# A change to a kernel

A Trainium2 kernel in raw Bass. Each change is traced through the code before it is run; then its result is given, and at the end why.

## The inputs

From the reference program:

~~~python
D_MODEL = 1024
BATCH = 1
SEQ = 512
DEPTH = 1
CTX_LEN = 256
GRID_W = 64
D_MIX = D_MODEL
HEAD_DIM = 64
ATT_HEADS = 8
ATT_KV_HEADS = 2
GQA_GROUP = ATT_HEADS // ATT_KV_HEADS
D_ATT = ATT_HEADS * HEAD_DIM
D_ATT_KV = ATT_KV_HEADS * HEAD_DIM
ATT_SCALE = HEAD_DIM ** -0.5
ROPE_THETA = 10000.0
ROPE_PAIRS = HEAD_DIM // 4
Q_BLOCK = 128
RWKV_HEADS = 8
RWKV_HEAD = 64
D_RWKV = RWKV_HEADS * RWKV_HEAD
D_DECAY_LORA = 64
D_AAA_LORA = 64
D_GATE_LORA = 128
D_RWKV_IN = 3 * D_RWKV + D_DECAY_LORA + D_AAA_LORA + D_GATE_LORA
D_IN = D_ATT + 2 * D_ATT_KV + D_RWKV_IN
ATT_CUTS = (D_ATT, D_ATT + D_ATT_KV, D_ATT + 2 * D_ATT_KV)
RWKV_CUTS = (D_RWKV, 2 * D_RWKV, 3 * D_RWKV, 3 * D_RWKV + D_DECAY_LORA,
             3 * D_RWKV + D_DECAY_LORA + D_AAA_LORA)
N_EXPERTS = 16
CAPACITY_FACTOR = 2
D_EXPERT = D_MODEL
N_MOD = 6
LN_EPS = 1e-5
RMS_EPS = 1e-6
GN_EPS = 64e-5
L2_EPS = 1e-12
ALPHA = (2.0 * DEPTH) ** 0.25
BETA = (8.0 * DEPTH) ** -0.25
DEPTH_2 = 2
N_HEADS_DIL = 6
def setup_inputs(seed=0):
    out = dict(first_inputs(seed))
    for name, value in second_inputs(seed + 1).items():
        if name != "x":
            out[name + "_2"] = value
    return out
def setup_inputs(seed=0):
    import zlib
    import numpy as np
    out = dict(_drawn_inputs(seed))
    spreads = {}
    factors = {'q_gain': 8.0,
     'k_gain': 8.0,
     'decay_up': 8.0,
     'lnx_g': 4.031,
     'lnx_b': 8.0,
     'diff_subln_gain_2': 4.851}
    for name, (base, spread) in spreads.items():
        noise = np.random.default_rng([zlib.crc32(name.encode()), seed]).standard_normal(out[name].shape)
        drawn = base * np.exp(spread * noise) if base else spread * noise
        out[name] = __import__('jax').numpy.asarray(drawn.astype(out[name].dtype))
    for name, factor in factors.items():
        out[name] = (out[name] * factor).astype(out[name].dtype)
    return out
~~~

## The kernel

This version passes the check below. Parts that the changes do not touch are left out, as marked.

~~~python
from contextlib import ExitStack
import math
import numpy as np
import concourse.bass as bass
from concourse import mybir
F32 = mybir.dt.float32
F32R = mybir.dt.float32r
ALU = mybir.AluOpType
ACT = mybir.ActivationFunctionType
AX = mybir.AxisListType
P = 128
D = 1024
KD = D // P
T, TC = 512, 256
# ... lines 15 to 17 left out
HD = 64
NH, NKV = 8, 2
NE, CAP = 16, 64
# ... lines 21 to 26 left out
SLOT = 4096
RING = 4
# ... lines 29 to 51 left out
        same = (c // (2 * n)) == (k // (2 * n))
# ... lines 53 to 85 left out
        self.name, self.engine, self.sem, self.marks = name, engine, sem, marks
# ... lines 87 to 96 left out
def build(nc, a, out, known, final, upto, debug):
    ctx = ExitStack()
    marks = Marks(known, final)
    with ctx:
# ... lines 101 to 116 left out
        banks = ctx.enter_context(nc.psum_tensor("banks", [P, 8, 512], F32))
# ... lines 118 to 123 left out
        def region(off, *shape):
            n = int(np.prod(shape))
            if off < RING_WORDS:
                assert off + n <= RING_WORDS, (off, shape)
                return shaped(ring[:, off:off + n], shape)
            assert off + n <= ARENA, (off, shape)
            return shaped(arena[:, off - RING_WORDS:off - RING_WORDS + n], shape)
# ... lines 131 to 153 left out
        V, S, TE, G = nc.vector, nc.scalar, nc.tensor, nc.gpsimd
        views = {"final_x": None}
        def program(l_):
            me = l_
            n_loads, smalls, stages = [0], {}, []
# ... lines 159 to 198 left out
            def small(key, pairs, after=None, when=()):
                smalls[key] = (small_in[len(smalls)], 16 * len(pairs))
                if me.name == "sp":
                    for k in when:
                        me.wait_ge(*past(*k))
                    if after:
                        for e in ("pe", "act", "dve", "pool"):
                            me.wait_ge(*past("end", after, e))
                    for dst, src in pairs:
                        me.engine.dma_start(dst, src).then_inc(smalls[key][0], 16)
# ... lines 209 to 236 left out
            def products(name, groups, act_extra=None, dve_extra=None, pool_fn=None, units=(), depth=2, fence=True, before=None, presplit=0, begun=None):
# ... lines 238 to 241 left out
                def f_pe(l):
                    for i, g in enumerate(groups):
                        if g is None:
                            continue
                        if i >= 8:
                            l.wait_ge(*past(name, "read", i - 8 if groups[i - 8] else i - 16))
# ... lines 248 to 252 left out
                        for k in g.get("have", ()):
                            l.wait_ge(*smalls[k])
# ... lines 255 to 308 left out
            def copy_out(dst, view=lambda b: b):
                def read(l, bank):
# ... lines 311 to 331 left out
            def norm_stage(name, src, dst, tiles, need, affine=None, into=None):
# ... lines 333 to 336 left out
                def f_dve(l):
                    for k in need:
                        l.wait_ge(*smalls[k])
# ... lines 340 to 378 left out
            rows = m.take(P)
# ... lines 380 to 419 left out
            class Mods:
# ... lines 421 to 430 left out
                def rows(self, l, i, bank=None):
# ... lines 432 to 439 left out
                    l.did(ins.then_inc(l.sem, 1), self.name, "rows", i)
# ... lines 441 to 465 left out
                def partial(self, l, i, bank=None):
                    l.wait_ge(*past(self.name, "rows", i))
# ... lines 468 to 491 left out
            def transpose_groups(src, dst_of, n_tiles, tile0, nk, col=None, width=P):
                gs = []
                for k in range(nk):
                    def read(l, bank, k=k):
# ... lines 496 to 571 left out
            for j in range(NRW):
                u, hi, lo, n = unit(768 + j * P, P)
                for t0, t1, o in ((0, T, 1), (T, NALL, 3)):
                    def read(l, bank, j=j, t0=t0, t1=t1, o=o):
# ... lines 576 to 600 left out
            def h_pe(l):
                l.wait_ge(*smalls["cols"])
                l.wait_ge(*past("end", "norm1", "dve"))
                l.did(TE.transpose(banks[:, 0, 0:34], rows[0:34, :], ident[0:34, 0:34]).then_inc(l.sem, 1), "h", "cols")
# ... lines 605 to 648 left out
                for t in range(NT):
                    l.wait_ge(*past("h", "read", 0, t))
# ... lines 651 to 655 left out
            def h_act(l):
                def of(dst, k, v, at_):
                    return S.activation(dst, v, ACT.Identity, bias=modcol[:, k, at_:at_ + 1], scale=modcol[:, 8 + k, at_:at_ + 1])
                def read(u, t):
# ... lines 660 to 714 left out
            def attention(name, pairs, width, score, val, dst, scale, bufs, bias=None, lam=None, need=(), mid=None, pool_fn=None,
# ... lines 716 to 765 left out
                            l.did(ins.then_inc(l.sem, 1), name, "S", 2 * k + v)
                def first_scores(l):
                    for k in need:
                        l.wait_ge(*smalls[k])
# ... lines 770 to 866 left out
                                                         op0=ALU.mult, op1=ALU.add).then_inc(l.sem, 1), name, "P", u)
                        else:
                            l.did(V.tensor_scalar(p1, p1, c[:, 4:5], None, ALU.mult).then_inc(l.sem, 1), name, "P", u)
# ... lines 870 to 909 left out
                def out_(l, k):
                    p, t = steps[k]
                    if t == NT - 1:
                        l.wait_ge(*past(name, "pv", k))
                        for to, rows in dst(pairs[p]):
                            l.did(S.activation(to, banks[rows, 7, :], ACT.Copy).then_inc(l.sem, 1), name, "out", p)
# ... lines 916 to 928 left out
                        l.did(S.activation(p1, p1, ACT.Copy, scale=cs(u)[:, 4:5]).then_inc(l.sem, 1), name, "N", u)
# ... lines 930 to 938 left out
                                               banks[:, tb_of[k, g][0], 0:m * P], ACT.Copy).then_inc(l.sem, 1), name, "T", k, g)
# ... lines 940 to 974 left out
            def part_two():
# ... lines 976 to 994 left out
                def qk_dve(l):
# ... lines 996 to 1007 left out
                    l.did(V.tensor_scalar(rms[:, 1, :], rms[:, 0, :], 1.0 / HD, RMS_EPS, ALU.mult, ALU.add).then_inc(l.sem, 1), "qk_var")
# ... lines 1009 to 1011 left out
                    for t in range(NT):
                        v = heads10(qkv[:, t, 0:640])
                        l.did(V.tensor_tensor(v, v, rms[:, 0, 10 * t:10 * t + 10].unsqueeze(2).to_broadcast([P, 10, HD]), ALU.mult).then_inc(l.sem, 1))
                    for t in range(NTC):
                        v = heads10(kvc[:, t, 0:128])
                        l.did(V.tensor_tensor(v, v, rms[:, 0, 40 + 2 * t:42 + 2 * t].unsqueeze(2).to_broadcast([P, 2, HD]), ALU.mult).then_inc(l.sem, 1))
                    l.wait_ge(*l.own())
                    l.wait_ge(*smalls["qk"])
                    for t in range(NT):
                        l.did(V.tensor_tensor(heads10(qkv[:, t, 0:512]), heads10(qkv[:, t, 0:512]),
                                              gain2[:, 0:HD].unsqueeze(1).to_broadcast([P, NH, HD]), ALU.mult).then_inc(l.sem, 1))
                        l.did(V.tensor_tensor(heads10(qkv[:, t, 512:640]), heads10(qkv[:, t, 512:640]),
                                              gain2[:, HD:2 * HD].unsqueeze(1).to_broadcast([P, NKV, HD]), ALU.mult).then_inc(l.sem, 1))
                    for t in range(NTC):
                        l.did(V.tensor_tensor(heads10(kvc[:, t, 0:128]), heads10(kvc[:, t, 0:128]),
                                              gain2[:, HD:2 * HD].unsqueeze(1).to_broadcast([P, NKV, HD]), ALU.mult).then_inc(l.sem, 1))
# ... lines 1028 to 1047 left out
                def qk_pe(l):
                    l.wait_ge(*smalls["qk"])
# ... lines 1050 to 1058 left out
                def turn_qk(first_scores):
# ... lines 1060 to 1086 left out
                    def f_act(l):
                        l.wait_ge(*past(qt, "k_made", 1))
                        l.did(S.activation(kT[:, T:NALL], banks[:, 1, 0:NALL - T], ACT.Copy).then_inc(l.sem, 1), qt, "k", 1)
                        for p in (1, 3):
                            l.wait_ge(*past(qt, "q_made", p))
                            l.did(S.activation(qT[:, p, :], banks[:, q_bank[p], :], ACT.Copy, scale=HD ** -0.5).then_inc(l.sem, 1), qt, "q", p)
                    def f_dve(l):
                        l.wait_ge(*past(qt, "k_made", 0))
                        l.did(V.tensor_copy(kT[:, 0:T], banks[:, 0, :]).then_inc(l.sem, 1), qt, "k", 0)
                        for p in (0, 2):
                            l.wait_ge(*past(qt, "q_made", p))
                            l.did(V.tensor_scalar(qT[:, p, :], banks[:, q_bank[p], :], HD ** -0.5, None, ALU.mult).then_inc(l.sem, 1), qt, "q", p)
# ... lines 1099 to 1114 left out
                def after_rows(pool_fn):
                    def f(l):
                        l.wait_ge(*past(md, "rows", last))
# ... lines 1118 to 1136 left out
            def part_three():
# ... lines 1138 to 1155 left out
                half = low.take(16)
# ... lines 1157 to 1196 left out
                halfk, halfa = half[:, 0:4], half[:, 8:16]
# ... lines 1198 to 1203 left out
                tok = lambda n, d: slice(order[d][n] * P, order[d][n] * P + P)
                halves64 = (slice(0, 64), slice(64, P))
                quad = lambda b: slice(32 * b, 32 * b + 32)
                small("rwkv", [(masks, a["k_gram"].rearrange("d p n -> p d n")),
# ... lines 1208 to 1217 left out
                def keys_pool(l):
                    l.did(G.tensor_scalar(half, cols[:, 18:34], 0.5, None, ALU.mult).then_inc(l.sem, 1), "half")
# ... lines 1220 to 1319 left out
                ctxs = slice(T, NALL)
                x_bank = (4, 5, 6, 7)
                def tail_in(l):
                    l.wait_ge(*smalls["rwkv"])
# ... lines 1324 to 1383 left out
                def tail_act(l):
                    l.wait_ge(*past("half"))
# ... lines 1386 to 1429 left out
                small("gate", [(gup, a["gate_up"][0]), (lg, a["lnx_g"].to_broadcast([P, 512])),
                               (lb, a["lnx_b"].to_broadcast([P, 512]))], when=last_keys)
                small("w_out_att", [(wo_att, wo[:, 0:4, :])])
# ... lines 1433 to 1435 left out
                small("ln1_first", [(g1, a["ln1_g"].to_broadcast([P, D])), (b1, a["ln1_b"].to_broadcast([P, D])),
                                    (x1[:, 2, :], xrow(2))], when=[(f"rk{NTA - 1}", "RA1", 0), (f"rk{NTA - 1}", "RA1", 1)])
                small("w_out_rw", [(wo_rw, wo[:, 4:KD, :])], when=[(f"seq{NTA - 2}", "Y_made", 1)])
                small("ln1_tile1", [(x1[:, 1, :], xrow(1))], when=[("fixed", 1), ("fixed", 2)])
# ... lines 1440 to 1445 left out
                heads8 = lambda ap: ap.rearrange("p (h n) -> p h n", n=HD)
                over8 = lambda ap: ap.unsqueeze(2).to_broadcast([P, 8, HD])
                gn = "group_norm"
                def gate_pe(l, t):
                    if t >= 2:
                        l.wait_ge(*past("gtm", t - 2))
                    else:
                        l.wait_ge(*smalls["gate"])
# ... lines 1454 to 1458 left out
                def fixed_pool(l, t):
                    l.did(G.tensor_tensor(heads8(fixed[:, t, :]), vt(t).rearrange("p q (x c) -> p (q x) c", x=2), over8(bonus[:, t, :]),
                                          ALU.mult).then_inc(l.sem, 1), "fixed", t)
                    l.wait_ge(*smalls["gate"])
# ... lines 1463 to 1470 left out
                def mean_dve(l, t):
# ... lines 1472 to 1474 left out
                    l.did(V.tensor_scalar(mu8[:, t, :], mu8[:, t, :], 1.0 / HD, None, ALU.mult).then_inc(l.sem, 1))
# ... lines 1476 to 1483 left out
                def var_dve(l, t):
# ... lines 1485 to 1487 left out
                    l.did(V.tensor_scalar(va8[:, t, :], va8[:, t, :], 1.0 / HD, GN_EPS, ALU.mult, ALU.add).then_inc(l.sem, 1), gn, "var", t)
# ... lines 1489 to 1506 left out
                js = lambda q: slice((q % 4) * P, (q % 4 + 1) * P)
                of32 = lambda bank: bank[:, 0:256].rearrange("p (g n) -> p g n", n=32)
                def step(n):
# ... lines 1510 to 1513 left out
                    def step_pe(l):
# ... lines 1515 to 1566 left out
                        def pair_p(d):
                            l.wait_ge(*past(co, "XT", 4, d))
                            l.wait_ge(*past(co, "Amf", d, 1))
                            for g in range(8 * d, 8 * d + 8):
                                for b in range(2):
                                    f, s_ = first(d, b), second(d, b)
                                    ins = TE.matmul(cols_of(lower(d), g)[quad(f)], Amf[quad(s_), d, g % 8, of_amf(d, quad(f))],
                                                    XTp[quad(s_), g, :], start=True, stop=True, tile_position=(32 * s_, 32 * f))
                            l.did(ins.then_inc(l.sem, 1), co, "P1_made", 5, d)
                        def pair_x(d):
                            l.wait_ge(*past(co, "P1", 5, d))
                            for g in range(8 * d, 8 * d + 8):
                                for b in range(2):
                                    f, s_ = first(d, b), second(d, b)
# ... lines 1581 to 1583 left out
                                    if b == d:
                                        ins = TE.matmul(cols_of(upper(d), g)[quad(s_)], p1, Xp[quad(f), g, :], start=True, stop=True,
                                                        tile_position=(32 * f, 32 * s_))
# ... lines 1587 to 1715 left out
                        if not more:
                            l.wait_ge(*smalls["w_out_att"])
# ... lines 1718 to 1746 left out
                    def step_act(l):
# ... lines 1748 to 1767 left out
                        def joined(d):
                            f, s_ = first(d, d), second(d, d)
                            l.wait_ge(*past(co, "X_made", 5, d))
                            l.did(S.activation(shaped(X64a, (8, 64))[quad(s_), :, 32 * (f % 2):32 * (f % 2) + 32], of32(upper(d))[quad(s_)],
# ... lines 1772 to 1778 left out
                        def keys(d):
# ... lines 1780 to 1814 left out
                        if more:
# ... lines 1816 to 1818 left out
                            else:
                                over_act(l, slice(0, T), past(ro, "max", 3), "over")
# ... lines 1821 to 1850 left out
                        if more:
                            keys(0)
                            keys(1)
                        else:
                            last.update(w_out=w_out, u_out=u_out)
                    def step_dve(l):
# ... lines 1857 to 1883 left out
                        def pairs(d):
                            l.wait_ge(*past(co, "X_made", 5, d))
                            for b in range(2):
                                f, s_ = first(d, b), second(d, b)
                                l.did(V.tensor_copy(XTf[quad(f), 8 * d:8 * d + 8, quad(s_)], of32(upper(d))[quad(f)]).then_inc(l.sem, 1),
# ... lines 1889 to 1957 left out
                        if n == 0:
                            vtm_copy(l, 2)
                            vtm_copy(l, 3)
                            kkn_scaled(l, slice(0, T), past(ro, "over"))
# ... lines 1962 to 2054 left out
            def part_four():
# ... lines 2056 to 2068 left out
                small("ln1", [(x1[:, 0, :], a["x"][0][0:P, :]), (x1[:, 3, :], a["x"][0][3 * P:T, :]),
                              (rw.rearrange("p (b j) e -> p b (j e)", j=2), a["router_w"][0].rearrange("(b p j) e -> p b (j e)", p=P, j=2)), (slots, a["k_slots"])],
                      when=[(seq, "Y_made", 1), ("group_norm", "terms", 0)])
# ... lines 2072 to 2091 left out
                def out_pe(l):
# ... lines 2093 to 2133 left out
                    l.wait_ge(*smalls["w_out_rw"])
# ... lines 2135 to 2144 left out
                    l.wait_ge(*smalls["ln1"])
# ... lines 2146 to 2230 left out
                def out_pool(l):
                    l.wait_ge(*smalls["ln1"])
# ... lines 2233 to 2237 left out
                def out_dve(l):
# ... lines 2239 to 2247 left out
                    def first_norm(t):
                        for hf in range(2):
                            v = slice(hf * 512, hf * 512 + 512)
# ... lines 2251 to 2271 left out
                    l.wait_ge(*smalls["ln1_first"])
                    l.wait_ge(*smalls["ln1_tile1"])
# ... lines 2274 to 2282 left out
                    l.wait_ge(*smalls["ln1"])
# ... lines 2284 to 2318 left out
                    for h, (e0, n) in enumerate(((0, 4), (4, 4), (8, 8))):
                        eh = slice(e0, e0 + n)
# ... lines 2321 to 2353 left out
                for q in range(PAIRS + 1):
# ... lines 2355 to 2359 left out
                    if q == 4:
                        small("ln2", [(g2, a["ln2_g"].to_broadcast([P, D])), (b2, a["ln2_b"].to_broadcast([P, D]))])
# ... lines 2362 to 2364 left out
                def ex_pe(l):
                    def gather(i):
                        k, part = i % 8, i // 8
                        cols, bank = ((slice(0, 256), banks[:, k, 0:256]), (slice(256, 512), banks[:, 4 + k % 4, 0:256]),
                                      (slice(512, 1024), banks[:, last_home[k], :]))[part]
# ... lines 2370 to 2443 left out
                    def scatter(q, part):
                        l.wait_ge(*past(ex, "y_lo", q))
                        for i in range(4 * part, 4 * part + 4):
# ... lines 2447 to 2449 left out
                            bank, ts, v = banks[:, 4 + i % 4, :], slice(t * P, (t + 1) * P), slice(hf * 512, (hf + 1) * 512)
# ... lines 2451 to 2455 left out
                    def scatter_end(q, i):
                        t, hf = i // 2, i % 2
                        ts, v = slice(t * P, (t + 1) * P), slice(hf * 512, (hf + 1) * 512)
# ... lines 2459 to 2466 left out
                    def end():
# ... lines 2468 to 2481 left out
                        l.wait_ge(*smalls["open"])
# ... lines 2483 to 2547 left out
                def ex_act(l):
# ... lines 2549 to 2565 left out
                    def down(q):
# ... lines 2567 to 2573 left out
                        for hf in range(2 if q < PAIRS - 1 else 0):
                            v = slice(hf * 512, (hf + 1) * 512)
# ... lines 2576 to 2587 left out
                def ex_dve(l):
                    def gated(q):
                        for hf in range(2):
                            v = slice(hf * 512, (hf + 1) * 512)
# ... lines 2592 to 2597 left out
                    def upped(q):
                        for hf in range(2):
                            v = slice(hf * 512, (hf + 1) * 512)
# ... lines 2601 to 2605 left out
                    def out(q):
# ... lines 2607 to 2611 left out
                        for hf in range(2):
                            v = slice(hf * 512, (hf + 1) * 512)
# ... lines 2614 to 2618 left out
                        for hf in range(2):
                            v = slice(hf * 512, (hf + 1) * 512)
# ... lines 2621 to 2623 left out
                    def added(q):
                        for i in range(8):
                            t, v = i // 2, slice(i % 2 * 512, (i % 2 + 1) * 512)
# ... lines 2627 to 2638 left out
                    for q in range(1, PAIRS + 1):
                        if 2 <= q < PAIRS:
                            added(q - 2)
                        if q == 1:
# ... lines 2643 to 2655 left out
                            for e in range(2):
                                hs = slice(64 * e, 64 * e + 64)
# ... lines 2658 to 2670 left out
            def part_five():
# ... lines 2672 to 2691 left out
                small("open", [(first_gain, gains[0, 0, :].unsqueeze(0).to_broadcast([P, D])),
                               (grows[0:96, :], gains.rearrange("l n (k p) -> (l n k) p", p=P)),
                               (grows[96:98, 0:64], a["diff_subln_gain_2"]), (grows[96:98, 64:128], a["diff_subln_gain_2"])],
                      when=[("experts", "up", NE // 2 - 1, 1)])
                small("second", [(ones2, a["k_ones2"]), (sbk, a["k_sb"]),
                                 (lamp, a["diff_lambda_2"].rearrange("l a n -> (l a n)").unsqueeze(0).to_broadcast([P, 256]))],
                      when=[("freed", "down", NE // 2 - 1, 1, e) for e in range(2)])
                lam_init = [0.8 - 0.6 * math.exp(-0.3 * l) for l in range(2)]
                lv = lam[:, 0:4].rearrange("p (l a) -> p l a", l=2)
                def lam_sums(l):
                    l.wait_ge(*smalls["second"])
# ... lines 2703 to 2705 left out
                def lam_exp(l):
                    if l is act:
                        l.wait_ge(*smalls["second"])
# ... lines 2709 to 2729 left out
                def gain_rows(key, mine, following, after):
                    row_of = lambda at_: gains[at_[0], at_[1], :].unsqueeze(0).to_broadcast([P, D])
                    small(key, [(dst, row_of(at_)) for dst, at_ in ((grow, mine), (gnext, following)) if at_], after=after)
# ... lines 2733 to 2739 left out
                def between(name, coef, key, last=False, done=None, ahead=None):
# ... lines 2741 to 2785 left out
                    def f_dve(l):
# ... lines 2787 to 2800 left out
                        def evac(t):
                            for hf in range(2):
                                l.wait_ge(*past(name, "hi", t, hf))
                                ks, ts = slice(4 * hf, 4 * hf + 4), slice(t * P, (t + 1) * P)
                                l.did(V.tensor_tensor(hT_lo[:, ks, ts], four(banks[:, 2 * t + hf, :]), hT_hi[:, ks, ts],
                                                      ALU.subtract).then_inc(l.sem, 1), name, "lo", t)
                        l.wait_ge(*smalls[key])
# ... lines 2808 to 2840 left out
                def opening(ahead):
# ... lines 2842 to 2897 left out
                    def f_dve(l):
# ... lines 2899 to 2921 left out
                        def evac(t):
                            for hf in range(2):
                                l.wait_ge(*past(name, "hi", t, hf))
                                ks, ts = slice(4 * hf, 4 * hf + 4), slice(t * P, (t + 1) * P)
                                l.did(V.tensor_tensor(hT_lo[:, ks, ts], four(banks[:, 2 * t + hf, :]), hT_hi[:, ks, ts],
                                                      ALU.subtract).then_inc(l.sem, 1), name, "lo", t)
                        l.wait_ge(*smalls["ln2"])
                        l.wait_ge(*smalls["open"])
# ... lines 2930 to 2953 left out
                def ffn(l_, f_, early, behind, hooks=None):
# ... lines 2955 to 2977 left out
                    for f in range(2):
# ... lines 2979 to 2982 left out
                        def read(l, bank, f=f):
# ... lines 2984 to 2987 left out
                        for j in range(2):
                            gs.append({"by": "dve" if j else "act", "read": read_up if j else read, "loads": [n], "unit": f,
# ... lines 2990 to 3025 left out
                    low, top = slice(0, T // 2), slice(T // 2, T)
# ... lines 3027 to 3153 left out
                    for s_ in range((NF + 3) // 4):
                        m_ = min(4, NF - 4 * s_)
                        n_loads[0] = n0 + 4 * (s_ + 2) if s_ % 2 else n0 + 4 * (s_ + 1) + 1
                        downs.append(stream(wd.rearrange("(f p) n -> p f n", p=P)[:, 4 * s_:4 * s_ + m_, :], (m_, D)))
                        if s_ == 1:
# ... lines 3159 to 3161 left out
                    for u in range(pairs):
# ... lines 3163 to 3165 left out
                        fs = slice(2 * u, 2 * u + 2)
# ... lines 3167 to 3172 left out
                    def s_pe(l):
                        l.wait_ge(*past(sx, "whole_lo"))
                        for f in range(2):
                            l.wait_ge(*past(nm, "read", f))
# ... lines 3177 to 3183 left out
                        for v in range(1, NU):
                            for p in (1, 5, 7, 6, 2, 3, 4) if v > 1 else (1, 7, 6, 5, 2, 3, 4):
                                name, k0, (b_hi, b_lo), o = PRODUCTS[p]
                                if v == 2 and p in (7, 6):
                                    l.wait_ge(*past(nm, "read", o))
# ... lines 3189 to 3201 left out
                                for k in range(4):
                                    TE.matmul(out_, a_hi[:, k0 + k, :], b_hi[:, k, :], start=(k == 0 and p not in FREE_BANK), stop=False,
                                              skip_group_check=True)
                                    TE.matmul(out_, a_hi[:, k0 + k, :], b_lo[:, k, :], start=False, stop=False, skip_group_check=True)
                                    ins = TE.matmul(out_, a_lo[:, k0 + k, :], b_hi[:, k, :], start=False, stop=(k == 3), skip_group_check=True)
                                l.did(ins.then_inc(l.sem, 1), sx, "P", p, v)
# ... lines 3208 to 3210 left out
                    def s_act(l):
# ... lines 3212 to 3242 left out
                        l.wait_ge(*past(nm, "read", 3))
# ... lines 3244 to 3303 left out
                    def down_pe(l):
                        def tile(u, t):
                            _, w_lo, w_hi, n = w_units[u]
                            for c in range(2):
                                f, ts = 2 * u + c, slice(t * P, (t + 1) * P)
                                for hf in range(2):
                                    ns = slice(hf * 512, (hf + 1) * 512)
# ... lines 3311 to 3343 left out
                def mixer(l_, early, behind):
                    nm = f"mix{l_}"
                    m5 = Stack(body)
                    qk = m5.take(16, T)
# ... lines 3348 to 3385 left out
                    for c0 in [c for c0, _ in unit_cols for c in ((0, P) if c0 == 0 else (c0,))]:
                        n = chunk_of[c0][0]
                        u, lo, hi = unit_of[c0]
                        if c0 in fm:
                            i = fm[c0]
                            hi, lo = (ap[:, :, 0:P] for ap in (hi, lo))
                            def read(l, bank, i=i):
                                if 10 <= i < 13:
                                    if l is act:
                                        l.did(S.activation(qk[:, i, :], bank, ACT.Copy, scale=HD ** -0.5).then_inc(l.sem, 1))
                                    else:
                                        l.did(V.tensor_scalar(qk[:, i, :], bank, HD ** -0.5, None, ALU.mult).then_inc(l.sem, 1))
                                else:
                                    copy_out(qk[:, i, :])(l, bank)
                            gs.append({"key": ("qk", i), "loads": n, "read": read, "unit": u, "cost": 1.0,
                                       "mms": three(lambda b: b, [((hi[:, k, :], lo[:, k, :]), (hT_hi[:, k, :], hT_lo[:, k, :]))
                                                                  for k in range(KD)])})
                        else:
                            width, v0 = tm[c0]
                            for t in range(NT):
                                ts = slice(t * P, (t + 1) * P)
                                gs.append({"key": ("v", v0, t), "loads": n, "unit": u, "cost": {384: 0.757, 256: 0.509}[width],
                                           "read": copy_out(vt[:, t, v0:v0 + width], lambda b, width=width: b[:, 0:width]),
# ... lines 3409 to 3412 left out
                    group_of = {g["key"]: i for i, g in enumerate(gs)}
# ... lines 3414 to 3419 left out
                    small(nm + "bias", [(b_dil[i], a["k_bias"][i, :, 0:T]) for i in range(6)], after=f"mid{l_}a")
                    b_dif = region(rest_end, 4, T)
                    small(nm + "bias2", [(b_dif, a["k_bias"][6:10, :, 0:T].rearrange("h p n -> p h n"))], when=[(nm, "used", 2)])
# ... lines 3423 to 3428 left out
                    half = lambda h: HD * (h % 2)
                    rows_of = lambda h: slice(half(h), half(h) + HD)
# ... lines 3431 to 3435 left out
                    sb_at = ws[0][0][0] % RING * SLOT
                    dil_sb = [region(sb_at + i * T, T) for i in range(6)]
                    dif_sb = [region(at_, 2, T) for at_ in (y_at_, y_at_ + D, sb_at + 3 * D, sb_at, sb_at + D, sb_at + 2 * D)]
# ... lines 3439 to 3452 left out
                    def bias_of(u):
                        c = slice(384 - P * tile_of(u), T)
# ... lines 3455 to 3469 left out
                    for k, (kd, p, t) in enumerate(steps):
                        if t == 0:
                            must[k - 1] = max(group_of["qk", i] for i in ((p, 3 + p) if kd == "dil" else (6 + p, 8 + p)))
                        if p == 0:
                            must[k + 2] = max(must.get(k + 2, 0), group_of["v", 0 if kd == "dil" else 384, t])
# ... lines 3475 to 3537 left out
                    def group_out(l, i):
                        l.wait_ge(*past(nm, "made", i))
                        gs[i]["read"](l, banks[:, bank_of(i), :])
                        l.name_last(nm, "read", i)
# ... lines 3542 to 3549 left out
                    def part_of_group(l, i, j0, j1):
                        g = gs[i]
                        if j0 == 0:
# ... lines 3553 to 3557 left out
                            if i >= OPEN and bank_free[i] is not None:
                                l.wait_ge(*past(nm, "read", bank_free[i]))
# ... lines 3560 to 3572 left out
                    def w_pe(l):
# ... lines 3574 to 3576 left out
                        def scores(k):
                            kd, p, t = steps[k]
                            if t == 0:
                                for i in (p, 3 + p) if kd == "dil" else (6 + p, 8 + p):
                                    l.wait_ge(*past(nm, "read", group_of["qk", i]))
                            for v in range(2):
                                u = 2 * k + v
                                if u < 2:
                                    l.wait_ge(*past(nm, "read", u))
                                elif u == 2 * DIL:
                                    l.wait_ge(*past(nm, "biased", 2 * DIL - 1))
                                    for i in in_scores:
                                        l.wait_ge(*past(nm, "read", i))
                                else:
                                    l.wait_ge(*past(nm, "biased", u - 2))
                            for v in range(2):
                                h, u = head(2 * k + v), 2 * k + v
                                if kd == "dil":
                                    ins = TE.matmul(scored(u), qk[rows_of(h), p, t * P:(t + 1) * P], qk[rows_of(h), 3 + p, 0:width(t)],
                                                    start=True, stop=True)
                                else:
                                    for e in range(2):
                                        hs = slice(half(h) + 32 * e, half(h) + 32 * e + 32)
                                        ins = TE.matmul(scored(u)[:, e, :], qk[hs, 6 + p, t * P:(t + 1) * P], qk[hs, 8 + p, 0:width(t)],
                                                        start=True, stop=True)
                                l.did(ins.then_inc(l.sem, 1), nm, "S", u)
                        def turn(k, which):
# ... lines 3604 to 3612 left out
                            l.name_last(nm, "all_turned", k)
                        def values(k):
                            kd, p, t = steps[k]
                            v0 = 0 if kd == "dil" else 384
                            if p == 0:
                                l.wait_ge(*past(nm, "read", group_of["v", v0, t]))
                            if k == 0:
                                for i in in_seven:
                                    l.wait_ge(*past(nm, "read", i))
# ... lines 3622 to 3625 left out
                            for j in range(n_key(k)):
                                for v in range(2):
                                    h = head(2 * k + v)
                                    ins = TE.matmul(banks[half(h):half(h) + HD, 7, t * P:(t + 1) * P], vt[:, j, v0 + h * HD:v0 + (h + 1) * HD],
# ... lines 3630 to 3649 left out
                    def w_act(l):
# ... lines 3651 to 3660 left out
                                l.did(S.activation(sb(u), sb(u), ACT.Copy, scale=cs(u)[:, 4:5]).then_inc(l.sem, 1), nm, "N", u)
# ... lines 3662 to 3670 left out
                                                   banks[:, turn_bank(k, g), 0:m * P], ACT.Copy).then_inc(l.sem, 1), nm, "T", k, g)
                        def out_(k):
# ... lines 3673 to 3675 left out
                            if t == NT - 1:
                                l.wait_ge(*past(nm, "pv", k))
                                l.did(S.activation(qk[:, p if kd == "dil" else 6 + p, :], banks[:, 7, :], ACT.Copy).then_inc(l.sem, 1),
# ... lines 3679 to 3686 left out
                        for k in range(-1, N + 2):
# ... lines 3688 to 3692 left out
                            evac(k - 1, slice(0, 1))
# ... lines 3694 to 3696 left out
                            evac(k - 1, slice(1, 2))
# ... lines 3698 to 3703 left out
                    def w_dve(l):
                        def biased(u):
                            l.wait_ge(*past(nm, "S", u))
                            if u == 0:
                                l.wait_ge(*smalls[nm + "bias"])
                                l.wait_ge(*past(nm, "used", 2))
                            elif u == 2 * DIL:
                                l.wait_ge(*smalls[nm + "bias2"])
                            if u >= 2 * DIL + 3 and u < 2 * DIL + 6:
                                l.wait_ge(*past(nm, "all_turned", DIL - 1))
                            elif u >= 6 and u != 2 * DIL + 2:
                                l.wait_ge(*past(nm, "all_turned", (u - 6) // 2))
                            l.did(V.scalar_tensor_tensor(out=both(u), in0=scored(u), scalar=32 ** -0.5 if is_dif(u) else HD ** -0.5,
# ... lines 3717 to 3734 left out
                                                             op0=ALU.mult, op1=ALU.add).then_inc(l.sem, 1), nm, "P", u)
                            else:
                                l.did(V.tensor_scalar(sb(u), sb(u), c[:, 4:5], None, ALU.mult).then_inc(l.sem, 1), nm, "P", u)
                        def unit(u):
                            if u < 2 * N:
                                biased(u)
                            if 0 <= u - 2 < 2 * DIL:
                                finish(u - 2)
                            if 2 * DIL <= u - 3 < 2 * N:
                                finish(u - 3)
                            if u < 2 * N:
                                highest(u)
                            if 1 <= u <= 2 * N:
                                inverse(u - 1)
                        split_unit(l, 1)
                        split_unit(l, 2)
                        group_out(l, 0)
                        split_unit(l, 3)
                        split_unit(l, 4)
                        group_out(l, 2)
                        for k in range(-1, N + 1):
                            beside(l, k - 1, 3)
                            unit(2 * k + 2)
                            beside(l, k, 0)
                            beside(l, k, 1)
                            unit(2 * k + 3)
                            beside(l, k, 2)
                    sq2 = region(y_at_, 2, T)
                    rs2 = region(y_at_ + 2 * T, 2, T)
                    sp = region(extra, 2, 1280)
                    ident_r = ffn_r(extra + 3328, P)
                    wt_homes = [region(sb_at, 1280), region(body + 3 * T, 1280), region(hT_at + 1536, 1280), region(hT_at + 2816, 1280)]
# ... lines 3767 to 3777 stand in the diff
                    w_units, m_units = [], []
                    for u in range(KD // 2):
                        n = wos[u // 2][0]
                        at_ = (n[0] % RING) * SLOT + (u % 2) * 2 * D
                        w_units.append((region(at_, 2, D), ring_r(at_, 2, D), ffn_r(ytmp_at + ((1 - u) * 2 * D if u < 2 else 13312 + (u - 2) * 2 * D), 2, D), n))
                    for ap, k, m_ in ((qk, 0, 2), (qk, 2, 1), (mixT, 3, 1), (mixT, 4, 2), (mixT, 6, 2)):
                        ks = slice(k, k + m_)
                        m_units.append((ap[:, ks, :], mix_lo[:, ks, :], mix_hi[:, ks, :], None))
# ... lines 3786 to 3791 stand in the diff
                        else:
                            l.wait_ge(*past(nm, "biased", 2 * N - 1))
                            for i_ in range(10, 16):
                                l.wait_ge(*past(nm, "read", group_of["qk", i_]))
                        for s_ in (0, 1, 3, 2):
                            b, c, _ = where[s_]
# ... lines 3798 to 3805 stand in the diff
                        for s_ in (0, 1, 3, 2):
                            b, c, _ = where[s_]
                            ins = TE.matmul(banks[:, 3 * (i % 2) + b, c:c + P], ident_r, barred_r, start=False, stop=True, skip_group_check=True)
                        l.did(ins.then_inc(l.sem, 1), nb, "z", i)
                    def softplus(l, i):
                        l.wait_ge(*past(nb, "z", i))
                        if i >= 2:
                            l.wait_ge(*past(nb, "zc", i - 2))
                        l.did(S.activation(sp[:, i % 2, :], flat(i), ACT.Softplus).then_inc(l.sem, 1), nb, "ln", i)
                    stage(nm, fence=False, pe=w_pe, act=w_act, dve=w_dve)
                    def st_pe(l):
                        def after_sums(i):
                            l.wait_ge(*past(nb, "ln", i))
                            from_ = lambda j, m: sp[:, i % 2, where[j][2]:where[j][2] + m * P]
                            later = {3: [], 2: [(1, from_(3, 1))], 1: [(1, from_(2, 1)), (2, after3[:, i % 2, :])],
                                     0: [(1, from_(1, 1)), (2, after2[:, i % 2, :])]}
                            for s_ in (0, 1, 3, 2):
                                b, c, _ = where[s_]
                                n = T - s_ * P
                                ins = TE.matmul(banks[:, 3 * (i % 2) + b, c:c + n], sbk[:, 0, :], from_(s_, NT - s_),
                                                start=False, stop=(s_ == 3), skip_group_check=True)
                                if s_ == 0:
                                    l.wait_ge(*past(nb, "sums", i))
                                for m, rest_ in later[s_]:
                                    ins = TE.matmul(banks[:, 3 * (i % 2) + b, c + m * P:c + m * P + rest_.shape[1]], sbk[:, 1, :], rest_,
                                                    start=False, stop=(m == later[s_][-1][0]), skip_group_check=True)
                                if s_ == 0:
                                    l.did(ins.then_inc(l.sem, 1), nb, "zc0", i)
                            l.did(ins.then_inc(l.sem, 1), nb, "zc", i)
                        def values(p, tiles_):
                            if tiles_[0] == 0:
                                for h in (2 * p, 2 * p + 1):
                                    l.wait_ge(*past(nb, "exp", h))
# ... lines 3839 to 3842 left out
                            for j in tiles_:
                                oj = where[j][2]
                                for h in (2 * p, 2 * p + 1):
                                    po = half(h)
                                    ins = TE.matmul(banks[po:po + HD, 6 + p % 2, j * P:T], vt[:, j, 640 + h * HD:640 + (h + 1) * HD],
# ... lines 3848 to 3856 left out
                        l.wait_ge(*past(nm, "read", len(gs) - 1))
# ... lines 3858 to 3906 left out
                    def st_dve(l):
                        for i in range(7):
                            if i == 4:
                                l.wait_ge(*past(nb, "sub_sd"))
                                l.did(V.scalar_tensor_tensor(out=mixT[:, 3:5, :], in0=qk[:, 6:8, :], scalar=gcols[:, 96 + l_:97 + l_],
# ... lines 3912 to 3921 left out
                                l.did(V.tensor_tensor(two[:, P:2 * P], v[:, 768:896], after3[:, i % 2, :], ALU.add).then_inc(l.sem, 1), nb, "sums", i)
                            if i == 0:
                                l.wait_ge(*past(nm, "out", 4))
                                l.did(V.tensor_tensor(sq2, qk[:, 6:8, :], qk[:, 6:8, :], ALU.mult).then_inc(l.sem, 1), nb, "squares")
                            if i >= 1:
# ... lines 3927 to 3932 left out
                                if h == 1:
                                    l.wait_ge(*past(nb, "sub_sums"))
                                    l.did(V.tensor_scalar(sq2, banks[:, 6:8, :], 1.0 / HD, NORM_EPS, ALU.mult, ALU.add).then_inc(l.sem, 1),
# ... lines 3936 to 3949 left out
                    def tile(u, t):
                        _, w_lo, w_hi, n = w_units[u]
                        ts = slice(t * P, (t + 1) * P)
                        for k in (2 * u, 2 * u + 1):
                            for hf in range(2):
                                ns = slice(hf * 512, (hf + 1) * 512)
# ... lines 3956 to 4065 left out
~~~

## The check

Each version is built for the chip and then run in the instruction-level simulator with its race detector on. The run must end, and the outputs must be finite and agree with the reference within bounds. A version can fail by a data race, a semaphore race, a deadlock, NaN or inf, wrong values, a read of memory that it has not written, or a refusal by the build. The simulator fills memory that was never written with NaN and refuses most reads of bytes that still belong to an earlier tile. The race detector takes semaphore waits and drains, with what follows from them, as order. Queue order serves between TensorE's matmuls and transposes, except in the row-tile case below; on another engine it does not order a compute instruction's write after an earlier compute instruction's read, whatever the distance. It also counts as data races, when nothing orders them, two engines on one PSUM bank and 32-partition quadrant, reads included; two matmuls from different row tiles of one tiling mode into one bank and quadrant; and two Pool instructions in which different Q7 cores both read or both write the same 16 partitions, the cores being counted from each operand's start partition. A wait on an engine's compute instruction covers its earlier compute instructions. Most reads of SBUF or PSUM bytes last written under another tensor's name are refused, padding included.

## Change 1, to the kernel above

~~~diff
--- before.py
+++ after.py
@@ -3767,11 +3767,16 @@
                     wt = lambda h: wt_homes[h % 4]
                     after3, after2 = region(extra + 2560, 2, P), region(extra + 2560 + 2 * P, 2, 2 * P)
                     nb = nm + "stick"
+                    swap_at = sb_at + 1280
                     where = {0: (0, 0, 0), 1: (1, 0, 512), 3: (1, 384, 896), 2: (2, 0, 1024)}
                     flat = lambda i: banks[:, 3 * (i % 2):3 * (i % 2) + 3, :].rearrange("p a b -> p (a b)")[:, 0:1280]
                     wo_src = a["w_out_2"][l_].rearrange("(k p) n -> p k n", p=P)
                     wos = [stream(wo_src[:, 4 * s_:4 * s_ + 4, :], (4, D)) for s_ in range(2)]
                     slot_user[first % RING] = (nb, "pv", 2)
+                    swapped = region(swap_at, 4, T)
+                    small(nm + "swapped", [(swapped[o:o + HD, 2 * e:2 * e + 2, :], qk[HD - o:P - o, 11 + 3 * e:13 + 3 * e, :])
+                                           for e in range(2) for o in (0, HD)],
+                          when=[(nm, "all_turned", N - 1)] + [(nm, "read", group_of["qk", i]) for i in (11, 12, 14, 15)])
                     slot_user[(first + 3) % RING] = (nm, "used", len(units) - 1)
                     mix_hi, mix_lo = h_r(hT_at, KD, T), mix_r(mixT_at, KD, T)
                     on = nm + "out"
@@ -3786,6 +3791,8 @@
                     def z(l, i):
                         if i >= 2:
                             l.wait_ge(*past(nb, "clamped0", i - 2))
+                            if i == 2:
+                                l.wait_ge(*smalls[nm + "swapped"])
                         elif i:
                             l.wait_ge(*past(nm, "T", N - 1, 1))
                             l.wait_ge(*past(nm, "read", max(i_ for i_ in bank_at if bank_at[i_] == 5)))
@@ -3798,8 +3805,12 @@
                             n = T - s_ * P
                             if s_ == 1 and i >= 2:
                                 l.wait_ge(*past(nb, "clamped", i - 2))
-                            ins = TE.matmul(banks[:, 3 * (i % 2) + b, c:c + n], qk[rows_of(i), 13 + i // 2, s_ * P:(s_ + 1) * P],
-                                            qk[rows_of(i), 10 + i // 2, s_ * P:T], start=(s_ != 3), stop=True, skip_group_check=(s_ == 3))
+                            if i >= 2 and s_ in (1, 2):
+                                rows, keys, queries = slice(HD - half(i), P - half(i)), swapped[:, 1 + i // 2, :], swapped[:, i // 2 - 1, :]
+                            else:
+                                rows, keys, queries = rows_of(i), qk[:, 13 + i // 2, :], qk[:, 10 + i // 2, :]
+                            ins = TE.matmul(banks[:, 3 * (i % 2) + b, c:c + n], keys[rows, s_ * P:(s_ + 1) * P],
+                                            queries[rows, s_ * P:T], start=(s_ != 3), stop=True, skip_group_check=(s_ == 3))
                         if i == 0:
                             l.wait_ge(*past("barred"))
                             l.wait_ge(*past(nb, "ident"))
~~~

### Trace

1. Hunks in order.
 - Hunk 1 adds `swap_at = sb_at + 1280` and `swapped = region(swap_at, 4, T)`, 2048 words of the ring. It adds `small(nm + "swapped", ...)` with four DMA pairs from `qk` tiles 11, 12, 14 and 15 into `swapped`. The DMAs have one semaphore with target 64 and a `when` list of `all_turned` N-1 and four `read` marks.
 - Hunk 2 makes `z(l, 2)` on TensorE wait for `smalls[nm + "swapped"]`.
 - Hunk 3 changes the operands of the score matmul for `i >= 2` and `s_ in (1, 2)`. It reads `swapped` on the opposite 64 partitions. The output banks `3 * (i % 2) + b` and the columns stay the same.

2. Contents of `swapped`. The pairs are `swapped[o:o + HD, 2 * e:2 * e + 2, :]` from `qk[HD - o:P - o, 11 + 3 * e:13 + 3 * e, :]`.
 - For o = 0, destination partitions 0-63 come from source partitions 64-127. For o = 64, destination 64-127 comes from source 0-63.
 - For e = 0, slots 0 and 1 hold tiles 11 and 12 (queries). For e = 1, slots 2 and 3 hold tiles 14 and 15 (keys).
 - All four slots and all 128 partitions are written, and the shapes [64, 2, 512] match on both sides.

3. Do the indices read the right head?
 - At i = 2, `half(2)` = 0, so the original rows are 0-63 of tiles 14 and 11. The new rows are `slice(64, 128)` of `swapped[:, 2]` and `swapped[:, 0]`, which hold tiles 14 and 11 from partitions 0-63.
 - At i = 3, `half` = 64, so the new rows are `slice(0, 64)` of the same two slots, holding partitions 64-127.
 - At i = 5, the slots are `1 + 2` = 3 and `2 - 1` = 1, which hold tiles 15 and 12.
 - The values are right, and both matmul operands start on the same partition. This closes on the index formulas.

4. Does the DMA overwrite live ring words? The range is sb_at + 1280 to sb_at + 3328.
 - It overlaps `dil_sb` (sb_at to sb_at + 3072). It also overlaps the `dif_sb` regions at sb_at + D, sb_at + 2 * D and sb_at + 3 * D.
 - These probabilities are transposed on TensorE, and `all_turned` N-1 is named after the last turn. The SP wait `(nm, "all_turned", N - 1)` covers the earlier TensorE reads. The turns follow the normalising writes marked N and P.
 - `wt_homes[0]` is sb_at to sb_at + 1280. It ends exactly where `swapped` begins, so there is no overlap.
 - The range ends at word 3328 of a 4096-word slot, so it stays inside the slot.

5. Are the `qk` sources written before the DMA reads them? The tiles are written by the `read` functions of groups ("qk", 11), 12, 14 and 15. The `when` list waits for each of these marks. Attention outputs later go to `qk[:, p]` or `qk[:, 6 + p]`, not to tiles 11 to 15. This source side closes.

6. Is the semaphore wait full? `small` records 16 * 4 = 64, and each of the four DMAs increments by 16. Only the full count is awaited, so an intermediate value cannot release the reader. The size of the list `small_in` is left out, so whether another entry exists cannot be judged. The later user of the ring slot depends on stream lines that are also left out.

7. Can the new wait close a cycle? `z(2)` needs the swap, and the swap needs `all_turned` N-1 and old `read` marks. All of these belong to stage nm. `z(1)` already waits for `past(nm, "T", N - 1, 1)`, the evacuation of the last turn. SP also reaches this `small` after the `wos` streams. Their slot waits are left out, but no printed line makes them depend on z(2). No cycle is visible.

8. Now the matmul outputs, run by hand at i = 2. The loop order is `for s_ in (0, 1, 3, 2)`, and the base bank is 3 * (2 % 2) = 0.
 - s_ = 0: bank 0, columns 0-511, rows 0-63 of `qk`.
 - s_ = 1: after `l.wait_ge(*past(nb, "clamped", 0))`, bank 1, columns 0-383, rows 64-127 of `swapped`.
 - s_ = 3: bank 1, columns 384-511, rows 0-63 of `qk`, because 3 is not in (1, 2).
 - s_ = 2: bank 2, columns 0-255, rows 64-127 of `swapped`.
 All four have K = 64 and M = 128, so they share one tiling mode. The row tile starts at the operands' first partition, 64 or 0.

9. Do s_ = 1 and s_ = 3 collide? Both write all 128 output partitions of bank 1, so they meet in all four quadrants. They come from row tiles 64 and 0. Their columns are disjoint, but the Trainium skill's PSUM page says collisions go by bank and quadrant rather than address. It also says that two TensorE writes from different row tiles of one tiling mode into one bank and quadrant raise the collision error or give wrong sums.

10. Is there an order between them? The only wait in the loop body is `if s_ == 1 and i >= 2`, and it stands before the s_ = 1 matmul. Between the s_ = 1 and s_ = 3 matmuls there is no wait, and neither carries an increment. Queue order serves between TensorE's matmuls except across row tiles of one tiling mode in one bank and quadrant, so it does not serve here. The Trainium skill's tensor-engine page shows matmuls on different row groups overlapping, starting about 4 ns apart. The old lines used `rows_of(i)` for both, one row tile, where queue order was enough.

11. Other pairs.
 - s_ = 0 and s_ = 2 each have a bank to themselves.
 - Head i = 3 uses banks 3 to 5, away from head 2. It repeats the same fault in bank 4: s_ = 1 on rows 0-63, s_ = 3 on rows 64-127.
 - The closing `ident_r` matmul has K = 128 and so another tiling mode.
 - For i < 2 the `else` arm keeps one row tile.
 - Heads 4 and 5 repeat the fault in banks 1 and 4.

12. Weighing. The data movement, indices and semaphore count hold as far as printed. The collision in bank 1 at head 2 is present on every schedule, because nothing separates the two neighbouring matmuls. It is first met in `z(2)`. The new operands are the same kind as the old ones, with partition starts 0 or 64, so no build refusal is visible. The forecast is a data race: a PSUM conflict between two row tiles.

Verdict before the run: it fails with a data race (chance of passing: 4 in 100).

### Result

The version failed with a data race.

~~~text
PsumBankConflict: PSUM bank conflict (core 0): PE WRITE(banks) and the earlier PE WRITE(banks) both use PSUM bank 1, partitions 0-31, and nothing orders them: the earlier instruction is PE instruction #11245 and engine PE is only synchronized with PE instructions through #11243. PSUM collision: two Tensor Engine matmuls from different row tiles (stationary operands at SBUF partitions 64 and 0, tiling mode 64x128) write the same PSUM bank quadrant (partitions 0-127 and 0-127) without ordering. The PE array runs different row tiles of one tiling mode concurrently; on trn2 this is NRT error 1004 (PSUM_COLLISION) at 4 or more fp32 columns per matmul and silently wrong sums at 1-2 columns.
Prior Instruction I-14017 :  PE Matmult wait:S[dve_results]>=1553 out=[dt.float32@banks_set+512:[[4096, 128], [1, 384]]] in=[dt.float32@ring_set+1054080:[[16384, 64], [1, 384]], dt.float32@ring_set+1055104:[[16384, 64], [1, 128]]] start_tensor_calc=True stop_tensor_calc=True tile_size=(64, 128) tile_position=(64, 0) 
Current Instruction I-14018 :  PE Matmult out=[dt.float32@banks_set+896:[[4096, 128], [1, 128]]] in=[dt.float32@arena_set+27024:[[36824, 64], [1, 128]], dt.float32@arena_set+28560:[[36824, 64], [1, 128]]] start_tensor_calc=False stop_tensor_calc=True tile_size=(64, 128) tile_position=(0, 0) 
~~~

## Trying a fix

Steps 8 to 10 found it. I-14017 is `s_ == 1` at `banks_set+512`, row tile 64; I-14018 is `s_ == 3` at `banks_set+896`, row tile 0. Bank 1 needs one row tile per head, so `s_ == 3` must read `swapped` too, curing heads 2 to 5.

~~~diff
--- before.py
+++ after.py
@@ -3806,5 +3806,5 @@
                             if s_ == 1 and i >= 2:
                                 l.wait_ge(*past(nb, "clamped", i - 2))
-                            if i >= 2 and s_ in (1, 2):
+                            if i >= 2 and s_ > 0:
                                 rows, keys, queries = slice(HD - half(i), P - half(i)), swapped[:, 1 + i // 2, :], swapped[:, i // 2 - 1, :]
                             else:
~~~

Both writers of the shared bank now start on the same partition, so queue order serves. `swapped` holds whole tiles, and columns 384 to 511 are written before `z(l, 2)` passes its wait. Banks 0 and 2 have one score matmul per head, and the `clamped0` and `clamped` waits separate heads. No count or space changes. The remaining risk is a later fault, such as a reuse of the ring words by left-out loads, which this stop hid. Chance of passing: 89 in 100.

The patched version passed the check.

The run confirms that one row tile in the shared bank cures the fault, with no added wait; the patched version was not run on a chip. It gives up a part of the change: in heads 2 to 5 only `s_ == 0` stays on the rows of `rows_of(i)`, so `s_ == 3` and `s_ == 2`, which write different banks, now share a row tile. "must read `swapped`" is too strong: returning `s_ == 1` to `rows_of(i)` would also leave bank 1 one row tile. "needs one row tile per head" is too strong as well: a TensorE wait on an increment of the first of the two matmuls would order them.

## Why change 1 failed

The deciding rule stands in the message and in the Trainium skill's PSUM page: matmuls from different row tiles of one tiling mode may not write one bank and quadrant together, and disjoint columns do not help. Before the change, `rows_of(i)` for every tile kept them on one row tile, where queue order serves.

A chip would meet the fault too: the message gives error 1004 at 4 or more fp32 columns, and these two matmuls write 384 and 128 (this kernel was not run on a chip).

The trace in hindsight. Steps 8 to 10 decided it, and they hold: the bank, the row tiles, the columns and the missing wait are those of the message. Step 11 rightly extends the fault to heads 3, 4 and 5.

The order of the ring writes in step 4 rested partly on left-out lines (the body of `turn` with its waits), and the slot waits in step 7 are left out too. The patched version keeps the copy, its semaphore and the wait unchanged and passed, which settles for the check the doubts about overwriting, a cycle, the size of `small_in` and the slot's later user.

To carry over. When a change moves some matmuls' operands to other SBUF partitions, list the PSUM bank of each of them and of every matmul that may be in flight beside them. Any two of one tiling mode that share a bank and quadrant must keep one row tile, or be ordered by a semaphore wait or a drain that covers the earlier one, even if their columns are disjoint.
